# A change to a kernel

A Trainium2 kernel in Tile. Each change is traced through the code before it is run; then its result is given, and at the end why.

## The inputs

From the reference program:

~~~python
D_MODEL = 1024
BATCH = 1
SEQ = 512
DEPTH = 2
GRID_W = 64
ROPE_THETA = 10000.0
EPS = 1e-6
Q_BLOCK = 128
MLA_HEADS = 8
MLA_Q_LORA = 256
MLA_KV_LORA = 128
MLA_NOPE = 64
MLA_ROPE = 32
MLA_V = 64
MLA_QK = MLA_NOPE + MLA_ROPE
GQA_HEADS = 8
GQA_KV_HEADS = 2
GQA_HEAD_DIM = 64
POOL_WINDOWS = (2, 4, 8, 16)
POOL_GROUPS = 4
POOL_GROUP = 128
POOL_WIDTH = POOL_GROUPS * POOL_GROUP
N_BRANCH = 3
MLA_OUT = MLA_HEADS * MLA_V
GQA_OUT = GQA_HEADS * GQA_HEAD_DIM
D_FF = 2816
CONV_W = 3
IN_SIZES = (MLA_Q_LORA, MLA_KV_LORA, MLA_ROPE,
            GQA_HEADS * GQA_HEAD_DIM, GQA_KV_HEADS * GQA_HEAD_DIM, GQA_KV_HEADS * GQA_HEAD_DIM,
            POOL_WIDTH, N_BRANCH * D_MODEL)
IN_WIDTH = (MLA_Q_LORA + MLA_KV_LORA + MLA_ROPE
            + (GQA_HEADS + 2 * GQA_KV_HEADS) * GQA_HEAD_DIM
            + POOL_WIDTH + N_BRANCH * D_MODEL)
kernel_name = 'hybrid_mla_gqa_pool_convffn_encoder'
_drawn_inputs = setup_inputs
def setup_inputs(seed: int = 0) -> dict:
    key = jax.random.key(seed)
    ks = jax.random.split(key, 24)
    f32 = jnp.float32
    def dense(k, shape, fan_in):
        return jax.random.normal(k, shape, f32) * (fan_in ** -0.5)
    def gain(k, shape):
        return 1.0 + 0.1 * jax.random.normal(k, shape, f32)
    L = DEPTH
    conv_center = jnp.zeros((CONV_W, 1), f32).at[CONV_W // 2].set(1.0)
    return {
        'x': jax.random.normal(ks[0], (BATCH, SEQ, D_MODEL), f32),
        'attn_norm_g': gain(ks[1], (L, D_MODEL)),
        'w_in': dense(ks[2], (L, D_MODEL, IN_WIDTH), D_MODEL),
        'mla_q_norm_g': gain(ks[3], (L, MLA_Q_LORA)),
        'mla_w_uq': dense(ks[4], (L, MLA_Q_LORA, MLA_HEADS * MLA_QK), MLA_Q_LORA),
        'mla_kv_norm_g': gain(ks[5], (L, MLA_KV_LORA)),
        'mla_w_ukv': dense(ks[6], (L, MLA_KV_LORA, MLA_HEADS * (MLA_NOPE + MLA_V)), MLA_KV_LORA),
        'mla_q_head_g': gain(ks[7], (L, MLA_QK)),
        'mla_k_head_g': gain(ks[8], (L, MLA_QK)),
        'gqa_q_head_g': gain(ks[9], (L, GQA_HEAD_DIM)),
        'gqa_k_head_g': gain(ks[10], (L, GQA_HEAD_DIM)),
        'pool_w': dense(ks[11], (L, POOL_GROUPS, POOL_GROUP, POOL_GROUP), POOL_GROUP),
        'pool_scale': gain(ks[12], (L, POOL_WIDTH)),
        'w_branch_mla': dense(ks[13], (L, MLA_OUT, D_MODEL), MLA_OUT),
        'w_branch_gqa': dense(ks[14], (L, GQA_OUT, D_MODEL), GQA_OUT),
        'w_branch_pool': dense(ks[15], (L, POOL_WIDTH, D_MODEL), POOL_WIDTH),
        'w_out': dense(ks[16], (L, D_MODEL, D_MODEL), D_MODEL),
        'ffn_norm_g': gain(ks[17], (L, D_MODEL)),
        'ffn_w_up': dense(ks[18], (L, D_MODEL, 2 * D_FF), D_MODEL),
        'ffn_conv_w': conv_center[None] + 0.3 * jax.random.normal(ks[19], (L, CONV_W, 2 * D_FF), f32),
        'ffn_conv_b': 0.01 * jax.random.normal(ks[20], (L, 2 * D_FF), f32),
        'ffn_w_down': dense(ks[21], (L, D_FF, D_MODEL), D_FF),
    }
def setup_inputs(seed=0):
    import zlib
    import numpy as np
    out = dict(_drawn_inputs(seed))
    spreads = {}
    factors = {'mla_q_norm_g': 7.654,
     'mla_kv_norm_g': 4.207,
     'mla_q_head_g': 6.963,
     'mla_k_head_g': 6.554,
     'gqa_q_head_g': 8.0,
     'gqa_k_head_g': 8.0,
     'ffn_conv_b': 5.543}
    for name, (base, spread) in spreads.items():
        noise = np.random.default_rng([zlib.crc32(name.encode()), seed]).standard_normal(out[name].shape)
        drawn = base * np.exp(spread * noise) if base else spread * noise
        out[name] = __import__('jax').numpy.asarray(drawn.astype(out[name].dtype))
    for name, factor in factors.items():
        out[name] = (out[name] * factor).astype(out[name].dtype)
    return out
~~~

## The kernel

This version passes the check below. Parts that the changes do not touch are left out, as marked.

~~~python
import heapq
from contextlib import ExitStack
import numpy as np
import concourse.bass as bass
import concourse.tile as tile
from concourse import mybir
from concourse._compat import with_exitstack
F32 = mybir.dt.float32
F32R = mybir.dt.float32r
I32 = mybir.dt.int32
AF = mybir.ActivationFunctionType
ALU = mybir.AluOpType
AX = mybir.AxisListType
PSUM = bass.MemoryType.PSUM
P = 128
T = 512
D = 1024
KC = D // P
# ... lines 19 to 21 left out
D_FF = 2816
FC = D_FF // P
WINDOWS = (2, 4, 8, 16)
SLOT = 512
NSLOT = 47
WIDE = 528
NWIDE = 5
RAW = 3
EXTRA = (("q", 2, (2, 5)), ("n", 2, (6, 7)), ("v", 1, (1, 3)))
SOONER = {1: 3 * KC, 0: 6 * KC}
LAG = {2: 1, 1: 4, 0: 8}
PRO = 0.47
PRE_A = 16
PRE_B = 8
# ... lines 36 to 41 stand in the diff
PLAN = {"gqa": (-4.2, -1.0, -0.2, 0.0, 0.65, 2.411, 4.57, 32.003)}
LEAD = {"mla": (1.2, 14)}
D_OUT, D_IN, D_LAT = 3.2, 4.0, 6.0
D_FREE, D_SUM = 0.8, 2.0
REST = 0.4
W_BIAS = 2.54
C_BIAS = 0.0
PRM_AG, PRM_FG, PRM_PS, PRM_CQ, PRM_CKV = 0, 8, 16, 20, 22
PRM_W0 = 23
PRM_W1 = PRM_W0 + 2 * FC
PRM_W2 = PRM_W1 + 2 * FC
PRM_B = PRM_W2 + 2 * FC
PRM_MQ = PRM_B + 2 * FC
# ... lines 55 to 57 left out
def _order(br):
    r, lag = [], LAG[br]
    for m in range(KC + lag):
        r += [(k, pos.index(m)) for k, b, pos in EXTRA if b == br and m in pos]
        if m < KC:
# ... lines 63 to 67 left out
UNITS = {"g": KC, "b": 4, "q": 4, "n": 2, "v": 2}
def _widths():
    r = [384] * KC + [T] * 8 + [T] * KC + [288] * 4 + [T] + [288] * 4
    for br in (2, 1, 0):
        late = []
        for k, _ in _order(br):
            if k in "nv":
                late = WIDTHS[k]
            else:
                r += WIDTHS[k][:1] + late + WIDTHS[k][1:]
                late = []
    return r + [T] * (2 * KC) + [T] * (4 * FC) + [T] * (2 * FC)
def _seven():
# ... lines 81 to 87 stand in the diff
    for wd in _widths() * L:
        if len(slots) <= KC or slots[-1] + wd > 1024:
            slots.append(0)
        pieces.append((len(slots) - 1, slots[-1], wd))
        slots[-1] += wd
    return pieces, slots
class Filler:
    def __init__(self, gen, total):
        self.gen, self.total, self.done = gen, total, 0
    def step(self):
        if self.done < self.total:
# ... lines 99 to 105 left out
    def finish(self):
        self.upto(self.total)
        for _ in self.gen:
            raise AssertionError("more units than said")
class Clock:
    SEM = 0.15
    def __init__(self):
        self.now, self.n, self.heap, self.busy = 0.0, 0, [], False
        self.fin, self.free, self.ready = 0.0, {}, {}
# ... lines 115 to 123 left out
    def took(self, engine, cost, lock=None):
        start = self.now + (0.0 if self.source is None else 0.13 if self.source == engine else self.SEM)
        start = max(start, self.free.get(engine, 0.0))
        self.free[engine] = start + cost
# ... lines 128 to 133 left out
        self.fin = max(self.fin, self.free[engine])
    def pop(self):
        t, _, fn = heapq.heappop(self.heap)
        keep, self.now = self.now, t
        busy, self.busy = self.busy, True
        self.fin = t
# ... lines 140 to 148 left out
    def done(self, *key):
        self.ready[key] = self.fin + self.SEM
    def need(self, *keys):
        for k in keys:
            while k not in self.ready:
                self.pop()
            self.to(self.ready[k])
    def has(self, *keys):
        return all(self.ready.get(k, 1e9) <= self.now for k in keys)
    def chain(self, *steps, after=0.2):
        def go(n, source=None, since=None):
            if n == len(steps):
                return
            keys, fn = steps[n] if isinstance(steps[n], tuple) else ((), steps[n])
            late = [self.ready.get(k, self.now + 0.5) for k in keys]
            if late and max(late) > self.now:
                self.at(max(late) - self.now, lambda: go(n))
                return
            eng, most = self.gives_way.get(fn, (None, 0.0))
            since = self.now if since is None else since
            if self.free.get(eng, 0.0) > self.now + 0.02 and self.now < since + most:
                self.at(self.free[eng] - self.now, lambda: go(n, source, since))
                return
            self.fin, self.source, self.last = self.now, source, None
            fn()
            source, self.source = self.last, None
            self.at(max(0.0, self.fin - self.now), lambda: go(n + 1, source))
        self.at(after, lambda: go(0))
# ... lines 177 to 182 left out
        self.ck, self.eng, self.kind, self.table = ck, eng, kind, 0
# ... lines 184 to 194 left out
    def activation(self, out, in_, func, **k):
        t = self.TABLE.get(func)
        if t and t != self.table and not (t == 2 and func is AF.Tanh and self.table == 3):
            self.table = t
            self.ck.took(self.kind, 1.28)
        self._count(out, 0.00082, (0.08 if in_.space is PSUM else 0.107) + 0.1 * sum(not isinstance(v, float) for v in k.values()))
        return self.eng.activation(out, in_, func, **k)
# ... lines 202 to 204 left out
    def tensor_tensor(self, out, *a):
        self._two(out, *a, ins=a[:2])
        return self.eng.tensor_tensor(out, *a)
# ... lines 208 to 231 left out
def trunk(ctx: ExitStack, tc: tile.TileContext, x, w, prm, gb, cst, pad, out):
    nc = tc.nc
    ctx.enter_context(tc.manual_schedule())
    ck = Clock()
    at, need, done, chain, low = ck.at, ck.need, ck.done, ck.chain, ck.low
    V, A, G = Engine(ck, nc.vector, "DVE"), Engine(ck, nc.scalar, "ACT"), Engine(ck, nc.gpsimd, "Pool")
    PE, SY = nc.tensor, nc.sync
    cp = ctx.enter_context(tc.tile_pool(name="cp", bufs=1))
    rawp = ctx.enter_context(tc.tile_pool(name="rawp", bufs=RAW))
    hlp = ctx.enter_context(tc.tile_pool(name="hlp", bufs=LA + 3))
# ... lines 242 to 247 left out
    def slot(name, dt=F32):
        uid[0] += 1
        t = sp.tile([P, SLOT], dt, tag="s", name=f"{name}_{uid[0]}")
        return t
    def wide(name):
        uid[0] += 1
        return wp.tile([P, WIDE], F32, tag="w", name=f"{name}_{uid[0]}")
    def small(name, shape, dt=F32, bufs=2):
        uid[0] += 1
        t = sm.tile(shape, dt, tag=name, name=f"{name}_{uid[0]}", bufs=bufs)
        return t
    nbank = {"acc": 2, "S": 1, "ST": 2, "AV": 2, "mi": 1}
    banks = {k: [0.0] * n for k, n in nbank.items()}
    def ps(tag):
        while not banks[tag]:
            ck.pop()
        ck.to(heapq.heappop(banks[tag]))
        uid[0] += 1
        t = pp.tile([P, T], F32, tag=tag, name=f"ps_{tag}_{uid[0]}", bufs=nbank[tag])
        return t
# ... lines 268 to 272 left out
    def free(tag):
        heapq.heappush(banks[tag], ck.fin + ck.SEM)
# ... lines 275 to 278 left out
    st = {"dma": 0, "split": 0, "use": 0}
    raws, halves, pool_only = {}, {}, [False]
    seven, sums = _seven(), []
    def w_dma():
        i = st["dma"]
        t = slot("raw") if i < KC else rawp.tile([P, 1024], F32, tag="raw", name=f"raw{i}")
        SY.dma_start(t[:, :swidth[i]], w[int(soff[i]):int(soff[i + 1])].rearrange("(p c) -> p c", p=P))
        raws[i] = t
        st["dma"] += 1
    def w_split():
        j = st["split"]
        sl, off, wd = pieces[j]
        while st["dma"] <= sl:
# ... lines 292 to 294 left out
        lo = hlp.tile([P, T], F32R, tag="wl", name=f"wl{j}")
        ck.fin = ck.now
        if j == 0:
            V.tensor_copy(hi[:, :wd], r)
        else:
            A.activation(hi[:, :wd], r, AF.Copy)
        e = V if j < KC else G if j < KC + 3 or pool_only[0] else pick(W_BIAS, ck.fin + ck.SEM)
        ck.free[e.kind] = max(ck.free.get(e.kind, 0.0), ck.fin + ck.SEM)
        e.tensor_tensor(lo[:, :wd], r, f(hi[:, :wd]), ALU.subtract)
        done("w", j)
        if j + 1 == len(pieces) or pieces[j + 1][0] > sl:
            at(max(0.0, ck.free[e.kind] - ck.now) + D_FREE, lambda: w_upto(sl + 1 + RAW))
        halves[j] = (hi, lo)
        st["split"] += 1
    def w_seven():
        j = st["split"]
        sl, off, wd = pieces[j]
        while st["dma"] <= sl:
            w_dma()
# ... lines 314 to 336 stand in the diff
            V.tensor_tensor(los[1], s, f(his[1]), ALU.subtract)
# ... lines 338 to 344 stand in the diff
        t = max(t, ck.now)
        dve, pool = (max(t, ck.free.get(e, 0.0)) for e in ("DVE", "Pool"))
        return V if dve + 0.61 + bias < pool + 1.18 else G
    def w_upto(n):
        while st["dma"] < min(len(swidth), n):
            w_dma()
    def w_ahead(j):
        while st["split"] <= min(j, len(pieces) - 1):
            (w_seven if seven[st["split"]] else w_split)()
    def wnext():
        j = st["use"]
        n, held = j, 1 + seven[j]
        while j > LA and n + 1 < len(pieces) and held + 1 + seven[n + 1] <= (LA + 3 if any(seven[j:n + 2]) else LA + 1):
            n += 1
# ... lines 359 to 365 stand in the diff
        ck.to(ck.now + rhs.shape[-1] / 2400.0 + 0.0135)
    def turn(o, src):
        PE.transpose(o, src, ident)
        ck.to(ck.now + 0.108)
    def mm3(o, lh, ll, rh, rl, start, stop):
        mm(o, lh, rh, start, False)
        mm(o, lh, rl, False, False)
        mm(o, ll, rh, False, stop)
    XM = cp.tile([P, KC, T], F32, tag="XM", name="XM")
    HH = cp.tile([P, KC, T], F32R, tag="HH", name="HH")
    HL = cp.tile([P, KC, T], F32R, tag="HL", name="HL")
    unit = cp.tile([P, P], F32R, tag="unit", name="unit")
    C = cp.tile([P, NCST], F32, tag="C", name="C")
    xsp = dp.tile([KC, P, T], F32, tag="xsp", name="xsp")
# ... lines 380 to 386 left out
    def split(hi, lo, src, scale=None, eng=None):
        steps = []
        if scale is None:
            steps.append(lambda: A.activation(hi, src, AF.Copy))
            steps.append(lambda: (eng or V).tensor_tensor(lo, src, f(hi), ALU.subtract))
        else:
            steps.append(lambda: A.activation(hi, src, AF.Copy, scale=scale))
            steps.append(lambda: V.scalar_tensor_tensor(lo, src, scale, f(hi), ALU.mult, ALU.subtract))
        return steps
    def norm_steps(gen, kc, g, sq):
# ... lines 397 to 399 left out
        def hi():
            A.activation(hh, xk, AF.Copy, scale=g)
            if sq is not None:
                A.activation(t[:, :T], xk, AF.Square)
        def lo():
            V.scalar_tensor_tensor(hl, xk, g, f(hh), ALU.mult, ALU.subtract)
            done("H", gen, kc)
        def add():
            if kc > 0:
                G.tensor_tensor(sq[:, :T], sq[:, :T], t[:, :T], ALU.add)
            done("sq", gen, kc)
        return [hi, lo, add]
# ... lines 412 to 435 left out
    def norm_begin(gen, sq):
        part = small("prt", [P, 16])
        parts[gen] = part
        chain(([("sq", gen, kc) for kc in range(KC)], lambda: V.tensor_reduce(
            part, sq[:, :T].rearrange("p (j r) -> p j r", r=32), AX.X, ALU.add, apply_transpose=True)),
              lambda: done("prt", gen), after=0.0)
    def norm_finish(gen, out, force=False):
        if gen not in parts or not (force or ck.ready.get(("prt", gen), 1e9) + D_SUM <= ck.now):
            return
        need(("prt", gen))
        s2 = ps("S")
        mm(s2[:, :16], C[:, C_GRP:C_GRP + P], parts.pop(gen), True, True)
        a, a4 = small("fac", [P, 16]), small("fac4", [P, 16])
        rt, rbc = out["rt"], out["rbc"] = small("rt", [P, 4]), slot("rbc")
        def mean():
            V.tensor_scalar(a, s2[:, :16], 1.0 / D, EPS, ALU.mult, ALU.add)
            free("S")
        def tokens():
            V.tensor_tensor(a4, a, C[:, C_SEL:C_SEL + 16], ALU.mult)
            V.tensor_reduce(rt, a4.rearrange("p (b g) -> p b g", g=4), AX.X, ALU.add)
            done("rt", gen)
        def rows():
            V.transpose(rbc[:, :T].rearrange("p (j r) -> p j r", r=32), bc(a.unsqueeze(2), [P, 16, 32]))
            done("rbc", gen)
        chain(mean, lambda: G.tensor_tensor(a, a, bc(mhalf, [P, 16]), ALU.pow), tokens, rows, after=0.3)
    def copy(out, in_, psum=True, bias=C_BIAS):
# ... lines 462 to 468 left out
        else:
            A.activation(out, in_, AF.Copy)
    parts = {}
    def bc(ap, shape):
        return ap.to_broadcast(shape)
    def rope_steps(dst, src, cs, sn, shape, half, eng2, eng=None):
        hold = []
        def parts():
            t2 = slot("rp2")
# ... lines 478 to 481 left out
            t2v = t2[:, :n].rearrange(lead, **dict(zip("ba" if len(shape) == 4 else "b", (shape[-1], shape[-2]))))
            hold.append(t2v)
            one, two = (Ellipsis, slice(0, half)), (Ellipsis, slice(half, 2 * half))
# ... lines 485 to 488 left out
        def add():
            if dst is src:
                V.tensor_tensor(dst, src, cs, ALU.mult)
            (eng or eng2).tensor_tensor(dst, dst, hold[0], ALU.add)
        return [parts, add]
    def layer(l, sq, xsrc):
        pr = prms[l]
        G1, G2 = 2 * l, 2 * l + 1
        MQ, MK = [[cp.tile([P, 4, 4, 96], F32, tag=f"{n}{g}", name=f"{n}{g}") for g in range(2)] for n in ("MQ", "MK")]
# ... lines 498 to 504 left out
        def tables():
# ... lines 506 to 510 left out
            for tb, o in zip(tabs, (0, 128)):
                for i, c0 in ((0, C_CG), (1, C_SG)):
                    G.tensor_tensor(
                        tb[:, 256 * i:256 * i + 256].rearrange("p (b f) -> p b f", b=4),
                        C[:, c0:c0 + 256].rearrange("p (b f) -> p b f", b=4),
                        bc(gt[:, None, o + 64 * i:o + 64 * i + 64], [P, 4, 64]), ALU.mult)
            for n, (o, c0) in enumerate(((256 + 64, C_CM), (352, C_SM), (384 + 64, C_CM), (480, C_SM))):
                G.tensor_tensor(
                    tabm[:, 128 * n:128 * n + 128].rearrange("p (b f) -> p b f", b=4),
                    C[:, c0:c0 + 128].rearrange("p (b f) -> p b f", b=4),
# ... lines 521 to 525 left out
        def tok_major(banks, wd, between=None):
            for kc in range(KC):
# ... lines 528 to 530 left out
                need(("H", G1, kc))
                if st["use"] <= 2:
                    late = ((HH, wl), (HL, wh)) if kc == 0 else ((HL, wh), (HH, wl))
                    for n, (x_, w_) in enumerate(((HH, wh), *late)):
                        for b in range(4):
                            mm(banks[b][:, :wd], x_[:, kc, b * P:b * P + P], w_[:, :wd], n == 0 and kc == 0, False)
                    continue
                for b in range(4):
                    bs = slice(b * P, b * P + P)
                    mm3(banks[b][:, :wd], HH[:, kc, bs], HL[:, kc, bs], wh[:, :wd], wl[:, :wd],
                        kc == 0, kc == KC - 1)
        def feat_major(acc, gen):
            for kc in range(KC):
                if kc:
                    yield
                if kc % 4 == 0:
                    wh, wl = wnext()
                need(("H", gen, kc))
                ws = slice((kc % 4) * P, (kc % 4) * P + P)
                mm3(acc, wh[:, ws], wl[:, ws], HH[:, kc, :], HL[:, kc, :], kc == 0, kc == KC - 1)
        def run(gen):
            for _ in gen:
# ... lines 553 to 555 left out
        latb = [ps(t) for t in ltags]
# ... lines 557 to 560 left out
        mx = [slot("mx") for _ in range(4)]
        ssc = small("ssc", [P, 4, 2])
        ssr = small("ssr", [P, 40])
        def lat_evac(b):
            A.activation(mx[b][:, :384], latb[b][:, :384], AF.Copy, scale=rtok(b))
# ... lines 566 to 569 left out
        def lat_mean():
            for c0, n in ((0, 256), (1, 128)):
                V.tensor_scalar(ssc[:, :, c0:c0 + 1], ssc[:, :, c0:c0 + 1], 1.0 / n, EPS, ALU.mult, ALU.add)
        def lat_norm(b):
            A.activation(mx[b][:, 0:256], mx[b][:, 0:256], AF.Copy, scale=ssc[:, b, 0:1])
            A.activation(mx[b][:, 256:384], mx[b][:, 256:384], AF.Copy, scale=ssc[:, b, 1:2])
# ... lines 576 to 582 left out
        def pool_steps(g, acc, tag):
# ... lines 584 to 594 left out
            def window(step):
                c0, c1 = rng[step]
# ... lines 597 to 626 left out
        def lat_turn():
# ... lines 628 to 643 left out
            steps = []
# ... lines 645 to 668 left out
        def gq_square(b):
            j = slot("gqs")
            A.activation(j[:, :T], gqb[b], AF.Square, scale=rtok(b))
            def sums():
# ... lines 673 to 732 left out
        def kv_evac(b):
# ... lines 734 to 737 left out
            def lo():
# ... lines 739 to 746 left out
        def gk_turn():
            kT = ps("S")
# ... lines 749 to 756 left out
            def lo():
# ... lines 758 to 768 left out
        def gates(br, okey, odst, mode):
            hold = {}
            def gate(m):
# ... lines 772 to 779 left out
            def branch(m):
                acc = ps("acc")
# ... lines 782 to 794 left out
                def add():
                    (V if mode == "last" else G).tensor_tensor(XM[:, m, :], XM[:, m, :], t[:, :T], ALU.add)
                def fin():
# ... lines 798 to 810 left out
            for k, m in _order(br):
# ... lines 812 to 815 left out
                more, first = True, tick
# ... lines 817 to 840 left out
                acc = ps("acc")
# ... lines 842 to 851 left out
        def q_out(g, b, acc):
# ... lines 853 to 856 left out
            def sums():
# ... lines 858 to 860 left out
        def q_norm(g):
# ... lines 862 to 868 left out
            def part(o, i):
# ... lines 870 to 874 left out
        def make_n(g):
# ... lines 876 to 881 left out
                acc = ps("acc")
# ... lines 883 to 893 left out
            def sums():
# ... lines 895 to 904 left out
        def n_out(g, p, acc):
# ... lines 906 to 910 left out
            def sums():
# ... lines 912 to 932 left out
                acc = ps("acc")
                two_blocks(acc, lh, ll, wh, wl, p)
                v_out(g, p, acc)
        def v_out(g, p, acc):
# ... lines 937 to 948 left out
            def lo():
# ... lines 950 to 959 left out
        def block_turn(what, h, srcs, n, rest=None):
# ... lines 961 to 979 left out
        def mla_turn(what, h):
            m, rest = (MQ[h // 4], pad[0]) if what == "tq" else (MK[h // 4], pad[1])
            chain(([("mq" if what == "tq" else "mk", l, h // 4)], lambda: None),
                  *block_turn(what, h, [(0, 4, m[:, :, h % 4, :])], 3, rest), after=0.0)
        def attention(kind, fill, okey, odst):
# ... lines 985 to 1002 left out
            def t_q(h):
# ... lines 1004 to 1009 left out
                def lo():
# ... lines 1011 to 1016 left out
            def t_pair(h):
# ... lines 1018 to 1021 left out
                    tp = ps("mi")
# ... lines 1023 to 1026 left out
                steps = []
                for i in range(2):
# ... lines 1029 to 1035 left out
                    def lo(i=i, qa=qa, qb=qb, own=own, other=other):
# ... lines 1037 to 1051 left out
            def t_k(h):
# ... lines 1053 to 1061 left out
                def lo():
# ... lines 1063 to 1072 left out
                sc = ps("S")
# ... lines 1074 to 1090 left out
            def a_part(h, k):
# ... lines 1092 to 1096 left out
                if k == 0:
                    both = small("nmt", [P, P], bufs=1)
# ... lines 1099 to 1120 left out
            def b_part(h, k):
# ... lines 1122 to 1128 left out
                for n, (a_, b_) in enumerate(pairs):
                    PE.matmul(sc, lhsT=s[a_][:, kb_], rhs=s[b_][:, :T], start=False, stop=n == len(pairs) - 1,
                              skip_group_check=True)
# ... lines 1132 to 1149 left out
            def weights(h, k, sc, release):
# ... lines 1151 to 1158 left out
                def lo():
                    V.tensor_tensor(pl[:, :T], sc, f(ph[:, :T]), ALU.subtract)
                    done(*key("pl", h, k))
                def rest():
# ... lines 1163 to 1195 left out
            def o_out(h):
# ... lines 1197 to 1199 left out
                raw, sums = ot
# ... lines 1201 to 1210 left out
                def add():
                    if h == 7:
                        V.scalar_tensor_tensor(raw[:, :T], sums[:, :T], warm, raw[:, :T], ALU.mult, ALU.add)
                        return
                    for j in (0, 64):
                        G.memset(sums[j:j + 1, :T], 0.0)
                    G.tensor_tensor(raw[:, :T], raw[:, :T], sums[:, :T], ALU.add)
                steps = [low(copies, 1.5, "ACT") if kind in LEAD else copies]
                if h % 2 == 1:
# ... lines 1220 to 1222 left out
                    steps += [way(0, lambda: V.transpose(turned[:, :T], sums[:, :T])),
                              lambda: V.reciprocal(inv, turned[:, :T].rearrange("p (b f) -> p b f", f=32)[:, :, 0])]
                    steps += [add, lambda: (A.activation(inv[32:64], inv[0:32], AF.Copy),
                                            A.activation(inv[96:128], inv[64:96], AF.Copy))]
                    steps += [way(0, lambda: V.transpose(sums[:, :T].rearrange("p (b f) -> p b f", f=32),
                                                         bc(inv.unsqueeze(2), [P, 16, 32])))]
                    steps += [lambda: (V if h == 7 else G).tensor_tensor(raw[:, :T], raw[:, :T], sums[:, :T], ALU.mult),
                              *split(oh[:, :T], ol[:, :T], raw[:, :T], eng=V if h == 7 else G),
                              lambda: done(okey, l, h // 2)]
                chain(*steps)
            def held_banks():
# ... lines 1234 to 1239 left out
                issued = set()
                for h in range(8):
# ... lines 1242 to 1245 left out
                    if not gqa or h % 2 == 0:
                        task(t_q, h, keys=q, bank="mi" if gqa and h == 0 else None, after=[(a_part, h - 1, 3)] if h else ())
# ... lines 1248 to 1262 left out
                def can(fn, args, keys, margin, bank, after, fills):
# ... lines 1264 to 1267 left out
                    if not all(ck.ready.get(k, 1e9) + margin <= ck.now for k in keys):
# ... lines 1269 to 1272 left out
                while todo:
                    for n, z in enumerate(todo):
# ... lines 1275 to 1300 left out
            def waits(fn, h, k=None):
                if fn is go_turn:
                    return [], None
                if fn is t_q:
                    if gqa and h == 0:
                        return [("gqn", l, b) for b in range(4)], "mi"
# ... lines 1307 to 1309 left out
                if fn is s_max:
                    return [key("q", h)] + [key("kh", h)] * (not gqa), "S"
                if fn is probs:
                    return [key("m", h), key("q", h)] + [key("kl", h)] * (not gqa), ("ST", "mi")
# ... lines 1314 to 1320 left out
            f0, first = fill.done, plan[0][0]
            for pos, fn, args in plan:
                target = f0 + (fill.total - f0) * min(1.0, (stretch(pos) - stretch(first)) / (end - stretch(first)))
# ... lines 1324 to 1329 left out
        def units(br):
            return sum(UNITS[k] for k, _ in _order(br))
        rest = {br: Filler(gates(br, *a), units(br)) for br, a in ((1, ("og", ogqa, "add")), (0, ("om", omla, "last")))}
        def beside(now, br):
            yield from now
            for _ in range(SOONER[br]):
                rest[br].step()
# ... lines 1337 to 1341 left out
        fa = Filler(beside(gates(2, "op", opool, "first"), 1), units(2) + SOONER[1])
# ... lines 1343 to 1355 left out
        fb = Filler(beside(left(rest[1]), 0), units(1) - SOONER[1] + SOONER[0])
# ... lines 1357 to 1361 left out
        rest[0].finish()
        pool_only[0] = False
        sq = slot("sq")
        tags = ("acc", "ST", "AV", "mi", "S")
        accs = {}
        for m, part in OUT_ORDER:
            tag = tags[m % 3]
            acc = accs[m] = accs.pop(m, None) or ps(tag)
            wh, wl = wnext()
            for kc in range(4 * part, 4 * part + 4):
                need(("mrg", l, kc))
                ws = slice((kc % 4) * P, (kc % 4) * P + P)
                mm3(acc, wh[:, ws], wl[:, ws], merged[kc][0][:, :T], merged[kc][1][:, :T], kc == 0, kc == KC - 1)
            if part == 0:
# ... lines 1376 to 1379 left out
            chain(resid, *norm_steps(G2, m, col(PRM_FG + m), sq))
        act, gated, fin, whole = {}, {}, {}, {}
# ... lines 1382 to 1386 left out
        def up_evac(c, part, acc, tag):
            ci = c + part * FC
            u, a = slot("u"), slot("a")
            def scale():
                V.tensor_tensor(u[:, :T], acc, fin["rbc"][:, :T], ALU.mult)
                free(tag)
            steps = [
                ([("rbc", G2)], scale),
# ... lines 1395 to 1400 left out
            if part == 0:
                def gate():
                    A.activation(a[:, :T], a[:, :T], AF.Silu)
                    gated[c] = a
                    done("gate", l, c)
                chain(*steps, gate)
                return
            p = c // 2
            if c % 2 == 0:
# ... lines 1410 to 1412 left out
                hs_ = slice(256 * (p % 2), 256 * (p % 2) + 256)
                act[p] = [z[:, hs_] for z in act["half"]]
                h, lo_ = act[p]
                def prod():
                    V.tensor_tensor(a[:, :T], a[:, :T], gated.pop(c)[:, :T], ALU.mult)
                    done("first", l, p)
                chain(*steps, ([("gate", l, c)], prod), *split(h, lo_, a[:, :256], eng=G), lambda: done("acth", l, p))
                return
            qt = ring[turn_[0] % 3]
            turn_[0] += 1
            q = ps(qt)
            t12, t34 = slot("t12"), slot("t34")
            new = [place("ah") for _ in range(6)]
            act[p] += new
            b21, b22 = q[:, :256], q[:, 256:]
# ... lines 1428 to 1435 stand in the diff
            def qfree():
                left2[0] -= 1
                if not left2[0]:
                    free(qt)
# ... lines 1440 to 1462 stand in the diff
                    banks_[b] = (tag, ps(tag))
                o = banks_[b][1][:, 256 * at_:256 * at_ + 256]
                i, k = left_[n]
                ws = slice(k * P, k * P + P)
# ... lines 1467 to 1497 stand in the diff
        turn_, n = [0], 0
        norm_begin(G2, sq)
        sq = None if last else slot("sq")
        def finish(m):
            SY.dma_start(out[m] if last else xsp[m], XM[:, m, :])
            if not last:
# ... lines 1504 to 1519 stand in the diff
                    products(k // 2, m, banks_, k == c0)
                unite(m, banks_, finish if c1 == FC else None)
        sums.clear()
        free("mi")
        free("S")
        return sq
    sq = slot("sq")
    nc.scalar.dma_start(prms[0][:, :PRM_W0], prm[0][:, :PRM_W0])
    warm = small("warm", [P, 1], bufs=1)
    ones = slot("ones", F32R)[:, :P]
# ... lines 1530 to 1539 left out
    idle = ps("mi")
    for _ in range(8):
        PE.matmul(idle, lhsT=ones, rhs=ones[:, None, :].to_broadcast([P, 4, P]), start=True, stop=True)
    free("mi")
    for kc in range(KC):
# ... lines 1545 to 1550 left out
    for j in range(KC):
        at(3.7 + 1.85 * (j > 0) + 1.5 * max(0, j - 1), lambda j=j: w_ahead(j))
    sqt, btags = {}, (None, "AV", "AV", "mi", "S", "AV", "AV", "mi")
    def square(kc):
        sqt[kc] = ps(btags[kc]) if kc else sq[:, :T]
# ... lines 1556 to 1562 left out
    for kc in range(KC):
        chain(*norm_steps(0, kc, prms[0][:, PRM_AG + kc:PRM_AG + kc + 1], None)[:2], after=3.4 + 1.27 * kc)
        at(8.6 + 0.72 * kc if kc < 5 else 9.0 + 1.27 * kc, lambda kc=kc: square(kc))
    chain(*[([("sqt", kc)], lambda kc=kc: sum_up(kc)) for kc in range(KC)], after=9.0)
# ... lines 1567 to 1570 left out
    assert st["use"] == len(pieces), st
def _blocks(wm, kcs):
    n = wm.shape[1]
    return wm.reshape(kcs, P, n).transpose(1, 0, 2).reshape(P, kcs * n)
def _cut(a):
    return [a[:, c:c + T] for c in range(0, a.shape[1], T)]
def _pack_weights(i):
    res = []
    for l in range(L):
        cq, ckv, kr, gq, gk, gv, pool, gate = np.split(
            i["w_in"][l], np.cumsum([256, 128, 32, 512, 128, 128, 512]), axis=1)
        def rows(*parts):
            wm = np.concatenate(parts, axis=1)
            return [wm[kc * P:kc * P + P] for kc in range(KC)]
        res += rows(cq, ckv)
        for g in range(4):
            res += _cut(_blocks(pool[:, g * P:g * P + P], KC))
        res += rows(gq)
        res += rows(gk, gv, kr)
        res.insert(len(res) - 4, i["pool_w"][l].transpose(1, 0, 2).reshape(P, T))
# ... lines 1591 to 1593 left out
        for br in (2, 1, 0):
            for k, m in _order(br):
                c = slice(m * P, m * P + P)
                if k == "g":
                    a, b = _cut(_blocks(gate[:, br * D:(br + 1) * D][:, c], KC))
                    res += [a] + late + [b]
                    late = []
                elif k == "b":
                    res += _cut(_blocks(wb[br][:, c], 4))
                elif k == "q":
                    res += [uq[kc * P:kc * P + P, m * 384:m * 384 + 384] for kc in range(2)]
                else:
                    c = slice(0, 64) if k == "n" else slice(64, P)
                    late = [ukv[:, 4 * m:4 * m + 4, c].reshape(P, 256)]
        for m, part in OUT_ORDER:
# ... lines 1609 to 1621 stand in the diff
    for (sl, _, _), a in zip(pieces, res):
        slots[sl].append(a)
    return np.concatenate([np.concatenate(a, axis=1).reshape(-1) for a in slots])
def _pack_params(i):
    def cols(v):
        return v.reshape(L, -1, P).transpose(0, 2, 1)
    def ones_after(v):
        return np.concatenate([v[:, :64], np.ones((L, 64), np.float32)], axis=1)
    cw = i["ffn_conv_w"]
    prm = np.concatenate([cols(i["attn_norm_g"]), cols(i["ffn_norm_g"]), cols(i["pool_scale"]),
                          cols(i["mla_q_norm_g"]), cols(i["mla_kv_norm_g"]),
                          cols(cw[:, 0]), cols(cw[:, 1]), cols(cw[:, 2]), cols(i["ffn_conv_b"]),
                          cols(ones_after(i["mla_q_head_g"])), cols(ones_after(i["mla_k_head_g"]))], axis=2)
    def swap(v):
        n = v.shape[1] // 2
        return np.concatenate([v[:, n:], v[:, :n]], axis=1)
    gq, gk, mq, mk = i["gqa_q_head_g"], i["gqa_k_head_g"], i["mla_q_head_g"], i["mla_k_head_g"]
    gbv = np.concatenate([gq, swap(gq), gk, swap(gk), mq, swap(mq[:, 64:]), mk, swap(mk[:, 64:])], axis=1)
    return np.ascontiguousarray(prm), np.ascontiguousarray(gbv)
def _tables(rot):
# ... lines 1642 to 1644 left out
    ang = np.concatenate([(t // GRID_W).astype(np.float32)[:, None] * inv,
                          (t % GRID_W).astype(np.float32)[:, None] * inv], axis=1).astype(np.float64)
# ... lines 1647 to 1649 left out
    return tok(np.concatenate([c, c], axis=1)), tok(np.concatenate([-s, s], axis=1))
def _constants():
# ... lines 1652 to 1663 left out
    return np.concatenate([np.eye(P, dtype=np.float32), cg, sg, cm, sm, edge, group, sel], axis=1)
def kernel(**inputs):
# ... lines 1666 to 1669 left out
    arrays = {
        "x": np.ascontiguousarray(i["x"][0].T).reshape(KC, P, T),
# ... lines 1672 to 1680 left out
    aps["out"] = nc.dram_tensor("out", (KC, P, T), F32, kind="ExternalOutput").ap()
# ... lines 1682 to 1686 left out
~~~

## The check

Each version is built for the chip and then run in the instruction-level simulator with its race detector on. The run must end, and the outputs must be finite and agree with the reference within bounds. A version can fail by a data race, a semaphore race, a deadlock, NaN or inf, wrong values, a read of memory that it has not written, or a refusal by the build. The simulator fills memory that was never written with NaN and refuses most reads of bytes that still belong to an earlier tile. Tile gives a tile its slot at its first write; tiles of one tag take their slots in the order in which the code first writes them, while other ready work may be reordered; a deadlock over slots is found when the kernel is built.

## Change 1, to the kernel above

~~~diff
--- before.py
+++ after.py
@@ -36,6 +36,9 @@
 LA = 3
 END = object()
 HALVES = ((0, 12), (12, 22))
+def _ups(c0, c1):
+    r = [(c, part) for c in range(c0, c1) for part in range(2)]
+    return r[c0 > 0:] + ([(c1, 0)] if c1 < FC else [])
 OUT_ORDER = [(0, 0), (1, 0), (0, 1), (1, 1)] + [(m, h) for m in range(2, KC) for h in range(2)]
 RSQRT_BITS = 1597463007.0
 SLACK = 35
@@ -81,7 +84,7 @@
     n = len(_widths()) - 6 * FC
     r = [False] * n
     for c0, c1 in HALVES:
-        r += [False] * (4 * (c1 - c0)) + [True] * (2 * (c1 - c0))
+        r += [False] * (2 * len(_ups(c0, c1))) + [True] * (2 * (c1 - c0))
     return r * L
 def _stream():
     pieces, slots = [], []
@@ -314,23 +317,23 @@
         r = raws[sl][:, off:off + wd]
         his, los = ([hlp.tile([P, T], F32R, tag=t, name=f"{t}{j}_{n}") for n in range(2)] for t in ("wh", "wl"))
         s = sums[j % 2]
-        a11, a12, a22, a21 = (r[:, n * P:n * P + P] for n in range(4))
-        s1, s2, s3, s4 = (s[:, n * P:n * P + P] for n in range(4))
+        a12, a11, a21 = (r[:, n * P:n * P + P] for n in (0, 2, 3))
+        s1, s2, s4 = (s[:, n * P:n * P + P] for n in (0, 2, 3))
         def first():
-            A.activation(s3, a21, AF.Copy)
+            A.activation(s2, a21, AF.Copy)
             done("a21", j)
             A.activation(his[0][:, :384], r[:, :384], AF.Copy)
         def rest():
             e = pick(W_BIAS)
             e.tensor_tensor(los[0][:, :384], r[:, :384], f(his[0][:, :384]), ALU.subtract)
+            done("wa", j)
             if j + 1 == len(pieces) or pieces[j + 1][0] > sl:
                 at(max(0.0, ck.free[e.kind] - ck.now) + D_FREE, lambda: w_upto(sl + 1 + RAW))
-        def add():
-            V.tensor_tensor(s1, s3, a22, ALU.add)
-        def sub():
-            V.tensor_tensor(s2, s1, a11, ALU.subtract)
+        def both():
+            V.tensor_tensor(s[:, :256].rearrange("p (a b) -> p a b", a=2), s2[:, None, :].to_broadcast([P, 2, P]),
+                            r[:, P:3 * P].rearrange("p (a b) -> p a b", a=2), ALU.subtract)
         def third():
-            V.tensor_tensor(s3, a11, s3, ALU.subtract)
+            V.tensor_tensor(s2, a11, s1, ALU.subtract)
         def fourth():
             V.tensor_tensor(s4, a12, s2, ALU.subtract)
         def lo():
@@ -338,7 +341,7 @@
             done("w", j)
         ck.ready.setdefault(("w", j - 2), 0.0)
         chain(([("w", j - 2)], first), rest, after=0.0)
-        chain(([("a21", j)], add), sub, third, fourth, lambda: A.activation(his[1], s, AF.Copy), lo, after=0.01)
+        chain(([("a21", j)], both), third, fourth, lambda: A.activation(his[1], s, AF.Copy), lo, after=0.01)
         halves[j] = his + los
         st["split"] += 1
     def pick(bias, t=0.0):
@@ -359,7 +362,8 @@
             held += 1 + seven[n]
         w_ahead(n)
         st["use"] += 1
-        need(("w", j))
+        if not seven[j]:
+            need(("w", j))
         return halves.pop(j)
     def mm(o, lhsT, rhs, start, stop):
         PE.matmul(o, lhsT=lhsT, rhs=rhs, start=start, stop=stop)
@@ -1428,8 +1432,8 @@
             t1, t2, t3, t4 = t12[:, :256], t12[:, 256:T], t34[:, :256], t34[:, 256:T]
             def prod():
                 V.tensor_tensor(q, a[:, :T], gated.pop(c)[:, :T], ALU.mult)
-            def diff(o, x_, y_):
-                return lambda: V.tensor_tensor(o, x_, y_, ALU.subtract)
+            def diff(o, x_, y_, op=ALU.subtract):
+                return lambda: V.tensor_tensor(o, x_, y_, op)
             def end(k):
                 return lambda: done("act", l, p, k)
             left2 = [2]
@@ -1440,23 +1444,28 @@
             def turns():
                 eng = V if c + 1 in (HALVES[0][1], HALVES[1][1]) else G
                 w0 = whole.pop(p)
-                chain(diff(t3, b22, w0[:, 256:T]), diff(t4, t2, b21), lambda: (done("q", l, p), qfree()),
+                chain(diff(t3, b22, w0[:, 256:T], ALU.add), diff(t4, b21, t2), qfree,
                       *split(new[4][:, :T], new[5][:, :T], t34[:, :T], eng=eng), end(2), after=0.0)
                 chain(*split(new[2][:, :T], new[3][:, :T], t12[:, :T], eng=eng), end(1), after=0.0)
             w0 = whole[p]
             chain(([("first", l, p)], diff(t1, w0[:, 256:T], w0[:, :256])), after=0.5)
-            chain(*steps, ([("gate", l, c)] + [("q", l, p - 1), ("act", l, p - 1, 0)] * (p > 0), prod), diff(t2, b22, t1), turns,
+            chain(*steps, ([("gate", l, c)], prod), diff(t2, b22, t1, ALU.add), turns,
                   *split(new[0][:, :T], new[1][:, :T], q), lambda: (done("act", l, p, 0), qfree()))
         def products(kp, m, banks_, first):
+            j = st["use"]
             his, los = (lambda z: (z[:2], z[2:]))(wnext())
-            need(("acth", l, kp), *[("act", l, kp, k) for k in range(3)])
             bh, bl, ah, al, ch, cl, dh, dl = act[kp]
             lo_, hi_ = slice(0, 256), slice(256, T)
             right = {1: (bh, bl), 2: (ah[:, lo_], al[:, lo_]), 3: (ah[:, hi_], al[:, hi_]), 4: (dh[:, hi_], dl[:, hi_]),
                      5: (ch[:, lo_], cl[:, lo_]), 6: (ch[:, hi_], cl[:, hi_]), 7: (dh[:, lo_], dl[:, lo_])}
-            left_ = {1: (0, 0), 2: (0, 1), 3: (1, 3), 4: (0, 2), 5: (1, 0), 6: (1, 1), 7: (1, 2)}
-            for n in (1, 2, 3, 4, 5, 6, 7):
-                b, at_ = divmod(n - 1, 2)
+            bank_ = {2: (0, 0), 3: (0, 1), 1: (1, 0), 6: (1, 1), 4: (2, 0), 5: (2, 1), 7: (3, 0)}
+            left_ = {1: (0, 2), 2: (0, 0), 3: (1, 3), 4: (0, 1), 5: (1, 0), 6: (1, 2), 7: (1, 1)}
+            from_ = {1: ("acth", l, kp), 2: ("act", l, kp, 0), 3: ("act", l, kp, 0), 4: ("act", l, kp, 2),
+                     5: ("act", l, kp, 1), 6: ("act", l, kp, 1), 7: ("act", l, kp, 2)}
+            seen = set()
+            for n in (2, 1, 3, 6, 5, 4, 7):
+                b, at_ = bank_[n]
+                need(from_[n], (("wa", "w")[left_[n][0]], j))
                 if b not in banks_:
                     tag = ring[turn_[0] % 3]
                     turn_[0] += 1
@@ -1467,31 +1476,27 @@
                 lh, ll = his[i][:, ws], los[i][:, ws]
                 rh, rl = right[n]
                 for q, (x_, y_) in enumerate(((lh, rh), (lh, rl), (ll, rh))):
-                    PE.matmul(o, lhsT=x_, rhs=y_, start=first and at_ == 0 and q == 0, stop=False, skip_group_check=True)
+                    PE.matmul(o, lhsT=x_, rhs=y_, start=first and b not in seen and q == 0, stop=False, skip_group_check=True)
                     ck.to(ck.now + 0.12)
+                seen.add(b)
         def unite(m, banks_, then):
             x0, x1 = XM[:, m, :], XM[:, m + 1, :]
             (t0, b0), (t1, b1), (t2, b2), (t3, b3) = (banks_[n] for n in range(4))
-            u = slot("u2")
-            p1, u2 = u[:, :256], u[:, 256:T]
-            lo_, hi_ = slice(0, 256), slice(256, T)
+            u, v = slot("u2"), slot("u3")
+            p1, u2, u3 = u[:, :256], u[:, 256:T], v[:, :256]
+            hi_ = slice(256, T)
             rush = then is not None and l == L - 1 and m == KC - 2
-            def twice(z):
-                return z[:, None, :].to_broadcast([P, 2, 256])
             def pair(z):
                 return z.rearrange("p (a b) -> p a b", a=2)
-            def add(o, z, op=ALU.add):
-                return lambda: V.tensor_tensor(o, o, z, op)
+            def add(o, y_, z, e=V):
+                return lambda: e.tensor_tensor(o, y_, z, ALU.add)
             e = V if rush else G
-            chain(lambda: A.activation(p1, b0[:, lo_], AF.Copy), add(x0[:, lo_], b0[:, lo_]), add(x0[:, lo_], b0[:, hi_]),
-                  lambda: free(t0),
-                  add(x0[:, hi_], b1[:, lo_]), add(x1[:, lo_], b1[:, hi_], ALU.subtract), lambda: free(t1),
-                  lambda: V.tensor_tensor(u2, p1, b2[:, hi_], ALU.add),
-                  add(x0[:, hi_], b2[:, lo_]), add(x1[:, hi_], b2[:, lo_]), lambda: free(t2),
-                  lambda: V.tensor_tensor(pair(x1), pair(x1), twice(b3[:, lo_]), ALU.add), lambda: free(t3),
-                  lambda: e.tensor_tensor(x0[:, hi_], x0[:, hi_], u2, ALU.add),
-                  lambda: then and then(m),
-                  lambda: e.tensor_tensor(pair(x1), pair(x1), twice(u2), ALU.add),
+            chain(lambda: A.activation(p1, b1[:, :256], AF.Copy), after=0.0)
+            chain(add(x0, x0, b0), lambda: free(t0), add(u2, p1, b1[:, hi_]), lambda: free(t1),
+                  add(x0[:, hi_], x0[:, hi_], b2[:, hi_]), add(x1, x1, b2), lambda: free(t2),
+                  add(u3, u2, b3[:, :256]), lambda: free(t3),
+                  add(x0, x0, u[:, :T], e), lambda: then and then(m),
+                  lambda: e.tensor_tensor(pair(x1), pair(x1), u3[:, None, :].to_broadcast([P, 2, 256]), ALU.add),
                   lambda: then and then(m + 1), after=0.0)
         last = l == L - 1
         ring = ("acc", "ST", "AV")
@@ -1504,16 +1509,15 @@
                 chain(*norm_steps(G2 + 1, m, prms[l + 1][:, PRM_AG + m:PRM_AG + m + 1], sq), after=0.0)
         for c0, c1 in HALVES:
             room[:] = spare
-            for c in range(c0, c1):
-                for part in range(2):
-                    tag = ring[turn_[0] % 3]
-                    turn_[0] += 1
-                    acc = ps(tag)
-                    for i, _ in enumerate(feat_major(acc, G2)):
-                        norm_finish(G2, fin, turn_[0] == 3 and i == 6)
-                    if turn_[0] == 3:
-                        sums[:] = [ps("mi"), ps("S")]
-                    up_evac(c, part, acc, tag)
+            for c, part in _ups(c0, c1):
+                tag = ring[turn_[0] % 3]
+                turn_[0] += 1
+                acc = ps(tag)
+                for i, _ in enumerate(feat_major(acc, G2)):
+                    norm_finish(G2, fin, turn_[0] == 3 and i == 6)
+                if turn_[0] == 3:
+                    sums[:] = [ps("mi"), ps("S")]
+                up_evac(c, part, acc, tag)
             for m in range(0, KC, 2):
                 banks_ = {}
                 for k in range(c0, c1, 2):
@@ -1609,13 +1613,13 @@
             res.append(_cut(_blocks(i["w_out"][l][:, m * P:m * P + P], KC))[part])
         up, dn = i["ffn_w_up"][l], i["ffn_w_down"][l]
         for c0, c1 in HALVES:
-            for c in range(c0, c1):
-                for o in (0, D_FF):
-                    res += _cut(_blocks(up[:, o + c * P:o + c * P + P], KC))
+            for c, part in _ups(c0, c1):
+                o = part * D_FF + c * P
+                res += _cut(_blocks(up[:, o:o + P], KC))
             for m in range(0, KC, 2):
                 for k in range(c0, c1, 2):
                     res.append(np.concatenate([dn[a * P:a * P + P, b * P:b * P + P] for a, b in
-                                               ((k, m), (k + 1, m), (k + 1, m + 1), (k, m + 1))], axis=1))
+                                               ((k + 1, m), (k + 1, m + 1), (k, m), (k, m + 1))], axis=1))
     pieces, swidth = _stream()
     assert [a.shape[1] for a in res] == [wd for _, _, wd in pieces]
     slots = [[] for _ in swidth]
~~~

### Trace

**Step 1. The hunks in order.**
- `_ups(c0, c1)`: a new list of (c, part) that moves up-unit (12, 0) before the first half's down products.
- `_seven`: flag counts come from `len(_ups)`.
- `w_seven`: block order in the raw slice, operand sums in PSUM `sums[j % 2]`, key `("wa", j)`, and one double-width subtract `both`.
- `wnext`: no wait on `("w", j)` for seven pieces.
- `up_evac`: signs of t2, t3 and t4; `("q", ...)` and the wait on the previous pair are gone.
- `products`: new tables for bank, left operand, key and order; start flag taken from `seen`.
- `unite`: new sums and a second slot `u3`.
- Up loop and `_pack_weights`: iterate `_ups`; new column order of the down weights.

**Step 2. Do piece counts and order agree?** `_ups(0,12)` has 24 entries plus (12,0), so 25. `_ups(12,22)` has 20, minus the first (`r[True:]`), plus nothing since c1 is FC, so 19. That makes 44 units, two pieces each, 88 = 4·22, which is what `_widths` gives. Seven flags are False×50, True×24, False×38, True×20. The down loop takes 4 values of m times 6 pairs = 24, then 4·5 = 20. The packer uses the same `_ups`, with `o = part * D_FF + c * P`; (12,0) packs up[:, 1536:1664], the first half of the up matrix, as the old `for o in (0, D_FF)` did. They match.

**Step 3. Weight sums.** The packer writes (k+1,m), (k+1,m+1), (k,m), (k,m+1), that is a12, a22, a11, a21. The code takes a12, a11 and a21 from n = 0, 2, 3. Does `both` overwrite its own broadcast input? `s1, s2, s4` come from blocks 0, 2, 3, and the output is `s[:, :256]`, blocks 0 and 1. The input s2 is block 2, so nothing overlaps. Results:
- block 0 = a21 − a22
- block 1 = a21 − a11
- block 2 = a11 − block 0 = a11 + a22 − a21
- block 3 = a12 − block 2 = a12 + a21 − a11 − a22

`third` overwrites block 2 only after `both` read a21 there, being later in the same chain. All 512 columns are written before `A.activation(his[1], s, AF.Copy)`. Each of these subtracts has one PSUM input and one SBUF input, so the limit of one PSUM tensor input per VectorE instruction (the Trainium skill, PSUM) is kept. The output is fp32.

**Step 4. Activation sums.** With w0 = (B11, B12) and q = (B21, B22): t1 = B12−B11, t2 = B22+B12−B11, t3 = B22+B12, t4 = B21−B22−B12+B11. `t34` is split after both of its halves; `t12` is split after t2. `turns` follows t2, and each diff has at most one PSUM input. The lines that set `whole` are left out, but their use in the t1 diff is unchanged.

**Step 5. Algebra.** From `left_` and `right`: P1 = a11·B11, P2 = a12·B21, P3 = block3·B22, P4 = a22·t4, P5 = block0·t1, P6 = block2·t2, P7 = block1·t3.
- C11 = P1+P2.
- C12 = P1+P6+P5+P3. The a11 terms give B11+(B22+B12−B11)−B22 = B12. The a22 terms cancel. The a21 terms cancel. a12 gives B22. Correct.
- C21 = P1+P6+P7+P4: a21 gives B11, a22 gives B21, a11 cancels. Correct.
- C22 = P1+P6+P7+P5: a22 gives B22, a21 gives B12. Correct.

In `unite`, b0 = (P2,P3), b1 = (P1,P6), b2 = (P4,P5), b3 = (P7,–). x0 gets b0; its upper half gets b2 upper (P5); then u = (P1, P1+P6). x1 gets b2 = (P4,P5), then u3 = P1+P6+P7 in both halves. This equals all four blocks. The upper half of b3 is never read.

**Step 6. Start flags.** The order is 2, 1, 3, 6, 5, 4, 7. For the first k: 2 starts b0 and 1 starts b1; 3 and 6 find their banks in `seen`. 5 starts b2 at columns 256:512, and its start clears the bits of the whole bank. 4 then writes columns 0:256 without start and overwrites, since its bits are clear; its q=1 and q=2 accumulate. 7 starts b3. At later k `first` is False, so everything accumulates. Had the flag stayed on `at_ == 0`, 4 would have cleared P5's bits; `b not in seen` closes that.

**Step 7. Are operands written before the matmuls?** `need(from_[n], (("wa", "w")[left_[n][0]], j))`. Index 0 waits on "wa", set after `los[0]`; index 1 waits on "w", set after `los[1]`. Activations: 1 uses bh (acth), 2 and 3 use the q split (key 0), 5 and 6 use t12 (key 1), 4 and 7 use t34 (key 2). `j = st["use"]` is taken before `wnext` raises it. Non-seven pieces still wait on "w". All emissions precede the reads.

**Step 8. Can raw or `hlp` slots be reused too soon?** The raw DMA follows `rest` by 0.8 µs of model time. `fourth` is the last raw reader in the other chain, now behind two vector operations instead of three, so it comes earlier relative to the DMA. `hlp` has LA+3 = 6 buffers and `held` is capped at 6. In the down phase, the matmuls of piece j−1 are issued before `wnext` of j. A `his[1]` written late is already counted in `held`.

**Step 9. The `unite` order.** p1's copy is its own chain, placed just before the main one at equal time. It has no key and no `low`, so the heap counter should pop it first; u2 then reads written bytes. Bank b1 is freed after u2, by which time both readers are issued. Pool reads only XM, u and v, all SBUF. `then(m)` follows the last add to x0, and `then(m + 1)` the last add to x1.

**Step 10. Removed waits.** `("q", l, p)` and the previous pair's key guarded only issue order; q, t12 and t34 are fresh tiles per pair. t2 needs t1 issued. t1 waits on "first", whose chain began two up-units earlier. One unit is 24 matmuls of about 0.227 µs, so roughly 10 µs of lead. For p = 0 this wait did not exist before either.

**Step 11. Slots and banks.** (12,0) takes `u` and `a`, and `gated[12]` now lives through the first down phase; `u3` adds one slot. Each pair gives seven placements on average, 42 in the first half, against 47 slots plus `room`. `place` and `spare` are left out, so the total cannot be formed. In the down phase t12, t34, products and convolution temporaries of the pairs are gone, which offsets the additions. The tightest point is (12,0)'s evacuation, about 5 µs after (11,1)'s. `room[:] = spare` is still reset after the first down phase, and part 0 visibly calls no `place`. PSUM rotation still takes four of six ring banks per m, and `ps` pops until one is freed.

**Step 12. Weighing.** Algebra, packing, flags and keys all close. The riskiest new access is matmul 4 into b2's lower half without start, closed by `b not in seen` with 5 first. What remains is slot pressure from the longer-lived `gated[12]` and `u3`, which would appear as a build-time deadlock; no printed line shows it. The forecast is a pass.

Verdict before the run: it passes the check (chance of passing: 80 in 100).

### Result

The version read memory that it had not written, or went out of bounds.

~~~text
RuntimeError: Attempt to read data for sbuf tensor wl181_1_5831 (id: 1072) accessed memory that's potentially conflicting with
  - wl179_1_5727 (line 318, id: 1051)
~~~

## Trying a fix

The message says that a matmul read `wl181_1`, the second low half of piece 181, while its bytes still belonged to `wl179_1`; line 318, on the `wl179_1` row, is the tile call. So the read was issued before `lo` wrote `los[1]`. In `products`, `wnext()` for 181 calls `w_ahead(183)`, and `w_seven` for 183 runs `ck.ready.setdefault(("w", 181), 0.0)`. With `lo` still pending, this forges the key, and `need` returns at once. The line is old; the change likely exposed it by dropping the waits on all of a pair's activations before its first matmul. The key must come from `lo` alone. Every non-seven piece sets its own, so the default serves only pending pieces. Deleting it also restores `first`'s wait before it overwrites the shared `sums[j % 2]`.

~~~diff
--- before.py
+++ after.py
@@ -340,5 +340,4 @@
             V.tensor_tensor(los[1], s, f(his[1]), ALU.subtract)
             done("w", j)
-        ck.ready.setdefault(("w", j - 2), 0.0)
         chain(([("w", j - 2)], first), rest, after=0.0)
         chain(([("a21", j)], both), third, fourth, lambda: A.activation(his[1], s, AF.Copy), lo, after=0.01)
~~~

`need` now pops the model's heap until `lo` has issued the write, and `first` of piece j retries until piece j - 2 is finished. No cycle arises: each piece waits only on an older one, and three held seven pieces fill exactly six `hlp` buffers. Issue order shifts, so slot pressure from `gated[12]` and `u3`, or a left-out line of the clock, could still show a second fault. A pass is likely. Chance of passing: 80 in 100.

The patched version passed the check.

The run confirms that without the `setdefault` the refused read of `wl181_1` is gone and no second fault shows; it was not run on a chip. The patch cures the fault. `first` of a piece writes the `sums[j % 2]` that the chain of the piece two earlier reads until its `lo` is issued. What exposed the old line is not settled, since no run tested one alteration alone. The try's guess of the dropped activation waits is weak: by the printed widths and packing, piece 181 is the third down piece, so its pair is `kp = 2`, and thirteen up-units follow that pair before the down products begin.

## Why change 1 failed

The deciding rule is in the code: `need` trusts any entry in `ck.ready`, whoever wrote it. In the kernel before the change the same entry could be forged, so only timing can have protected these lines: `lo` was issued before the key was forged, or at least before its readers.

A chip would be harmed: the matmul precedes the write in the traced program, so no dependency holds it back and it would multiply stale weights.

The trace in hindsight. Step 7 went wrong. It said "index 1 waits on "w", set after `los[1]`" and "All emissions precede the reads", assuming that `done` is the only writer of the "w" key. The `setdefault`, printed as context in the `w_seven` hunk, also writes it. Running `held` from a seven piece gives j+2, so `w_ahead(n)` can forge exactly the key about to be needed.

Step 8's cap of 6 holds, but it bounds the buffers and not the order of write and read. Step 12's "keys all close" is false, and so is its claim that only slot pressure remained, on which it forecast a pass. The slot deadlock that it feared did not appear, and the patched version keeps `gated[12]` and `u3`.

The kernel before the change calls `w_ahead(n)` ahead of `need(("w", j))` too, so that removed wait could itself be satisfied by a forged key.

To carry over. When a change moves or relies on a wait on a software-model readiness key, list every line that writes the key, including defaults such as `setdefault`. Check by index whether look-ahead for a later item can mark it ready before the producer is emitted.
